# A change to a kernel

A Trainium2 kernel in Tile. Each change is traced through the code before it is run; then its result is given, and at the end why.

## The inputs

From the reference program:

~~~python
D_MODEL = 1024
BATCH = 1
SEQ = 1024
DEPTH = 2
GRID_W = 64
HEAD_DIM = 64
BLOCK = 128
A_HEADS = 8
A_KV = 2
B_HEADS = 8
B_KV = 2
WINDOW = 128
C_HEADS = 16
NA_ROWS = 8
NA_COLS = 16
MEM_LEN = 256
M_HEADS = 4
M_HEAD_DIM = 128
MEM_W = M_HEADS * M_HEAD_DIM
REL_BUCKETS = 32
REL_MAX_DIST = 128
ROPE_THETA = 10000.0
EPS = 1e-6
MIX_EVEN = A_HEADS * HEAD_DIM + B_HEADS * HEAD_DIM + MEM_W
MIX_ODD = C_HEADS * HEAD_DIM + MEM_W
SPLIT_EVEN = [A_HEADS * HEAD_DIM, A_KV * HEAD_DIM, A_KV * HEAD_DIM,
              B_HEADS * HEAD_DIM, B_KV * HEAD_DIM, B_KV * HEAD_DIM,
              MEM_W, MIX_EVEN]
SPLIT_ODD = [C_HEADS * HEAD_DIM, C_HEADS * HEAD_DIM, C_HEADS * HEAD_DIM,
             MEM_W, MIX_ODD]
IN_EVEN = sum(SPLIT_EVEN)
IN_ODD = sum(SPLIT_ODD)
N_EVEN = (DEPTH + 1) // 2
N_ODD = DEPTH // 2
kernel_name = "hybrid_grid_encoder_block"
_drawn_inputs = setup_inputs
def setup_inputs(seed: int = 0) -> dict:
    key = jax.random.key(seed)
    ks = jax.random.split(key, 16)
    f32 = jnp.float32
    nrm = lambda k, shp: jax.random.normal(k, shp, dtype=f32)
    return {
        "x": nrm(ks[0], (BATCH, SEQ, D_MODEL)),
        "mem": nrm(ks[1], (BATCH, MEM_LEN, D_MODEL)),
        "norm_gain": 1.0 + 0.05 * nrm(ks[2], (DEPTH, D_MODEL)),
        "mem_norm_gain": 1.0 + 0.05 * nrm(ks[3], (D_MODEL,)),
        "w_in_even": nrm(ks[4], (N_EVEN, D_MODEL, IN_EVEN)) * D_MODEL ** -0.5,
        "w_out_even": nrm(ks[5], (N_EVEN, MIX_EVEN, D_MODEL)) * MIX_EVEN ** -0.5,
        "q_norm_a": 1.0 + 0.05 * nrm(ks[6], (N_EVEN, HEAD_DIM)),
        "k_norm_a": 1.0 + 0.05 * nrm(ks[7], (N_EVEN, HEAD_DIM)),
        "sink_b": 0.5 * nrm(ks[8], (N_EVEN, B_HEADS)),
        "rel_bias": 0.5 * nrm(ks[9], (REL_BUCKETS, B_HEADS)),
        "w_in_odd": nrm(ks[10], (N_ODD, D_MODEL, IN_ODD)) * D_MODEL ** -0.5,
        "w_out_odd": nrm(ks[11], (N_ODD, MIX_ODD, D_MODEL)) * MIX_ODD ** -0.5,
        "rpb_c": 0.5 * nrm(ks[12], (N_ODD, C_HEADS, 2 * NA_ROWS - 1, 2 * NA_COLS - 1)),
        "w_mem_kv": nrm(ks[13], (DEPTH, D_MODEL, 2 * MEM_W)) * D_MODEL ** -0.5,
        "final_norm_gain": 1.0 + 0.05 * nrm(ks[14], (D_MODEL,)),
    }
def setup_inputs(seed=0):
    import zlib
    import numpy as np
    out = dict(_drawn_inputs(seed))
    spreads = {}
    factors = {'norm_gain': 5.645,
     'mem_norm_gain': 8.0,
     'q_norm_a': 8.0,
     'k_norm_a': 8.0,
     'sink_b': 8.0,
     'rel_bias': 3.356}
    for name, (base, spread) in spreads.items():
        noise = np.random.default_rng([zlib.crc32(name.encode()), seed]).standard_normal(out[name].shape)
        drawn = base * np.exp(spread * noise) if base else spread * noise
        out[name] = __import__('jax').numpy.asarray(drawn.astype(out[name].dtype))
    for name, factor in factors.items():
        out[name] = (out[name] * factor).astype(out[name].dtype)
    return out
~~~

## The kernel

This version passes the check below. Parts that the changes do not touch are left out, as marked.

~~~python
from contextlib import ExitStack, contextmanager
import concourse.bass as bass
import concourse.tile as tile
import numpy as np
from concourse import mybir
F32 = mybir.dt.float32
F32R = mybir.dt.float32r
I32 = mybir.dt.int32
AF = mybir.ActivationFunctionType
OP = mybir.AluOpType
AX = mybir.AxisListType
PSUM = bass.MemoryType.PSUM
DRAM = bass.MemoryType.DRAM
T = 1024
D = 1024
KT = 8
MEM = 256
EPS = 1e-6
NEG = -1e30
UNIT = 4
E_QA, E_KA, E_VA, E_QB, E_KB, E_VB, E_QM, E_G = 0, 4, 5, 6, 10, 11, 12, 16
O_Q, O_K, O_V, O_QM, O_G = 0, 8, 16, 24, 28
TC = dict(schedule_with_timeline_sim=True)
class Trunk:
    def __init__(self, tc, io):
        self.tc = tc
        self.nc = tc.nc
        self.io = io
        self.n = 0
        self.bufs = {}
        self.late = []
    def name(self, base):
        self.n += 1
        return f"{base}_{self.n}"
    def st(self, tag, shape, dtype=F32, bufs=None, pool=None):
        pool = pool or self.ph
        return pool.tile(list(shape), dtype, name=self.name(tag), tag=tag, bufs=bufs or self.bufs.get(tag, 1))
    def ps(self, tag, shape=(128, 512)):
        return self.pp.tile(list(shape), F32, name=self.name(tag), tag="p_" + tag, bufs=self.bufs["p_" + tag])
    def tiny(self, n=16):
        return self.st("st", [128, n], pool=self.base, bufs=6)
    @contextmanager
    def phase(self, name, wsplit, **bufs):
        self.bufs = bufs
        self.wsplit = wsplit
        with self.tc.tile_pool(name=name, bufs=1, reuse_waits="tile") as self.ph, \
                self.tc.tile_pool(name=name + "_ps", bufs=1, space=PSUM, reuse_waits="tile") as self.pp:
            yield
    def copy(self, out, in_, scale=1.0):
        self.nc.scalar.activation(out, in_, AF.Copy, scale=scale)
    def split(self, h, l, src):
        self.copy(h, src)
        self.nc.vector.tensor_tensor(l, src, h, op=OP.subtract)
    def flip(self, outs_ins):
        for o, i in outs_ins:
            self.nc.tensor.transpose(o, i, self.ident)
    def wunit(self, src):
        nc = self.nc
        raw = self.st("wraw", [128, UNIT * 128], pool=self.base, bufs=4)
        nc.sync.dma_start(raw, src)
        h = self.st("wh", [128, UNIT, 128], F32R, pool=self.base, bufs=4)
        l = self.st("wl", [128, UNIT, 128], F32R, pool=self.base, bufs=4)
        hf, lf = (t.rearrange("p a b -> p (a b)") for t in (h, l))
        if self.wsplit[0] == "act":
            self.copy(hf, raw)
        else:
            nc.gpsimd.tensor_scalar(hf, raw, 1.0, 1.0, op0=OP.mult, op1=OP.mult)
        (nc.gpsimd if self.wsplit[1] == "pool" else nc.vector).tensor_tensor(lf, raw, hf, op=OP.subtract)
        return h, l
    def project(self, w, nts, moving, cols, sinks, units=tuple(range(KT // UNIT))):
        nc = self.nc
        acc = [[self.ps("pj") for _ in cols] for _ in nts]
        for u in units:
            ws = [self.wunit(w[nt, :, u * UNIT * 128:(u + 1) * UNIT * 128]) for nt in nts]
            for k in range(UNIT):
                for (h, l), row in zip(ws, acc):
                    for i, (s, m) in enumerate(((h, 0), (h, 1), (l, 0))):
                        for a, (c, n) in zip(row, cols):
                            nc.tensor.matmul(a[:, :n], s[:, k, :], moving(u * UNIT + k, c, n)[m],
                                             start=(u == units[0] and k == 0 and i == 0),
                                             stop=(u == units[-1] and k == UNIT - 1 and i == 2))
        for row, sink in zip(acc, sinks):
            for a, (c, n) in zip(row, cols):
                sink(a, c, n)
    def tokens(self, w, nt, sink, natural=False):
        nc = self.nc
        def moving(kt, c, n):
            if natural:
                r = c // 64
                return tuple(t[kt].rearrange("p (b r c) -> p r b c", b=8, r=16)[:, r:r + n // 64] for t in self.h)
            return tuple(t[kt][:, c:c + n] for t in self.h)
        cols = [(0, 512), (512, 512)]
        if self.bufs["p_pj"] > 1:
            return self.project(w, [nt], moving, cols, [sink])
        ws = [self.wunit(w[nt, :, u * UNIT * 128:(u + 1) * UNIT * 128]) for u in range(KT // UNIT)]
        for c, n in cols:
            a = self.ps("pj")
            for kt in range(KT):
                h, l = ws[kt // UNIT]
                mh, ml = moving(kt, c, n)
                for i, (s, m) in enumerate(((h, mh), (h, ml), (l, mh))):
                    nc.tensor.matmul(a[:, :n], s[:, kt % UNIT, :], m, start=(kt == 0 and i == 0),
                                     stop=(kt == KT - 1 and i == 2))
            sink(a, c, n)
    def rsqrt(self, v, shape):
        nc = self.nc
        ti = self.st("rq_i", shape, I32, pool=self.base, bufs=2)
        y = self.st("rq_y", shape, pool=self.base, bufs=2)
        t = self.st("rq_t", shape, pool=self.base, bufs=2)
        nc.vector.tensor_scalar(ti, v.bitcast(I32), 1, None, op0=OP.arith_shift_right)
        nc.vector.tensor_scalar(y.bitcast(I32), ti, -1, 0x5F3759DF, op0=OP.mult, op1=OP.add)
        for _ in range(3):
            nc.vector.tensor_tensor(t, y, y, op=OP.mult)
            nc.vector.scalar_tensor_tensor(t, t, -0.5, v, op0=OP.mult, op1=OP.mult)
            nc.vector.scalar_tensor_tensor(y, t, 1.5, y, op0=OP.add, op1=OP.mult)
        return y
    def squares(self, srcs):
        for s in srcs:
            n = s.shape[-1]
            sq = self.st("sq", [128, 512])[:, :n]
            self.nc.scalar.activation(sq, s, AF.Square)
            yield sq
    def rstd_rows(self, parts, count, nb):
        nc = self.nc
        ss = self.ps("ss")
        for i, a in enumerate(parts):
            for b in range(nb):
                nc.tensor.matmul(ss[:, b:b + 1], a[:, b * 128:(b + 1) * 128], self.inv_d,
                                 start=(i == 0 and b == 0), stop=(i == count - 1), skip_group_check=True)
        v = self.st("rq_v", [128, nb], pool=self.base, bufs=2)
        nc.vector.tensor_scalar(v, ss[:, :nb], EPS, None, op0=OP.add)
        y = self.rsqrt(v, [128, nb])
        p = self.ps("tr")
        self.flip((p[:, b * 128:(b + 1) * 128], y[:, b:b + 1].to_broadcast([128, 128])) for b in range(nb))
        return p[:, :nb * 128]
    def norm_split(self, src, rows, gain, h, l):
        n = rows.shape[-1]
        hn = self.st("hn", [128, 512])
        self.nc.vector.scalar_tensor_tensor(hn[:, :n], src, self.gain[:, gain:gain + 1], rows,
                                            op0=OP.mult, op1=OP.mult)
        self.split(h, l, hn[:, :n])
    def q_pair(self, w, nt, natural=False):
        nc = self.nc
        q0, q1 = (self.st("q", [128, T], F32R) for _ in range(2))
        def sink(p, c, n):
            self.copy(q0[0:64, c:c + n], p[0:64, :n], 0.125)
            self.copy(q1[64:128, c:c + n], p[64:128, :n], 0.125)
            nc.vector.scalar_tensor_tensor(q0[64:128, c:c + n], p[0:64, :n], 0.125, q0[0:64, c:c + n],
                                           op0=OP.mult, op1=OP.subtract)
            nc.vector.scalar_tensor_tensor(q1[0:64, c:c + n], p[64:128, :n], 0.125, q1[64:128, c:c + n],
                                           op0=OP.mult, op1=OP.subtract)
        self.tokens(w, nt, sink, natural)
        return q0, q1
    def k_pair(self, w, nt, natural=False):
        nc = self.nc
        kh = [self.st("k", [128, T], F32R) for _ in range(2)]
        kl = [self.st("k", [128, T], F32R) for _ in range(2)]
        def sink(p, c, n):
            for i in range(2):
                s = slice(64 * i, 64 * i + 64)
                self.copy(kh[i][s, c:c + n], p[s, :n])
                nc.vector.tensor_tensor(kl[i][s, c:c + n], p[s, :n], kh[i][s, c:c + n], op=OP.subtract)
        self.tokens(w, nt, sink, natural)
        for i in range(2):
            s, o = slice(64 * i, 64 * i + 64), slice(64 - 64 * i, 128 - 64 * i)
            nc.sync.dma_start(kh[i][o, :].bitcast(F32), kh[i][s, :].bitcast(F32))
            nc.sync.dma_start(kl[i][o, :].bitcast(F32), kl[i][s, :].bitcast(F32))
        return [(kh[i], kl[i]) for i in range(2)]
    def pair_tokens(self, w, nts, sinks):
        nc = self.nc
        ws = [[self.wunit(w[nt, :, u * UNIT * 128:(u + 1) * UNIT * 128]) for nt in nts] for u in range(KT // UNIT)]
        for c in (0, 512):
            acc = [self.ps("pj") for _ in nts]
            for kt in range(KT):
                mh, ml = (t[kt][:, c:c + 512] for t in self.h)
                for a, (h, l) in zip(acc, ws[kt // UNIT]):
                    for i, (s, m) in enumerate(((h, mh), (h, ml), (l, mh))):
                        nc.tensor.matmul(a, s[:, kt % UNIT, :], m, start=(kt == 0 and i == 0),
                                         stop=(kt == KT - 1 and i == 2))
            for a, sink in zip(acc, sinks):
                sink(a, c, 512)
    def v_pair(self, w, nt, natural=False):
        sink, v = self.v_sink()
        self.tokens(w, nt, sink, natural)
        return v
    def v_sink(self):
        nc = self.nc
        v = self.st("v", [128, 8, 2, 128], F32R)
        def sink(p, c, n):
            vt = self.st("vt", [128, 512])
            self.copy(vt, p)
            q = self.ps("pj")
            self.flip((q[:, b * 128:(b + 1) * 128], vt[:, b * 128:(b + 1) * 128]) for b in range(4))
            o = v[:, c // 128:c // 128 + 4, :, :]
            qv = q.rearrange("p (b h d) -> p b h d", b=4, h=2)
            self.copy(o[:, :, :, 0:64], qv)
            nc.vector.tensor_tensor(o[:, :, :, 64:128], qv, o[:, :, :, 0:64], op=OP.subtract)
        return sink, v
    def gate(self, w, nt):
        nc = self.nc
        sg = self.st("sg", [128, T])
        def sink(p, c, n):
            nc.scalar.activation(sg[:, c:c + n], p[:, :n], AF.Tanh, scale=0.5)
            nc.vector.scalar_tensor_tensor(sg[:, c:c + n], sg[:, c:c + n], 1.0, p[:, :n], op0=OP.add, op1=OP.mult)
        self.tokens(w, nt, sink)
        return sg
    def gated(self, w, nt, y, dst):
        sg = self.gate(w, nt)
        self.nc.vector.tensor_tensor(y, y, sg, op=OP.mult)
        self.nc.sync.dma_start(dst, y)
    def p_parts(self, tr, n):
        nc = self.nc
        ph = self.st("ph", [128, 512], F32R)
        pl = self.st("pl", [128, 512], F32R)
        self.copy(ph[:, :n], tr[:, :n])
        nc.vector.tensor_tensor(pl[:, :n], tr[:, :n], ph[:, :n], op=OP.subtract)
        return ph[:, :n], pl[:, :n]
    def mem_kv(self, w, mem, dst):
        nc = self.nc
        def moving(kt, c, n):
            return tuple(t[:, kt, :] for t in mem)
        for h in range(4):
            kv = self.st("mkv", [128, 4, MEM], F32R)
            def ksink(p, c, n, kv=kv):
                self.split(kv[:, 0, :], kv[:, 1, :], p[:, :n])
            def vsink(p, c, n, kv=kv):
                vt = self.st("vt", [128, 512])
                self.copy(vt[:, :n], p[:, :n])
                q = self.ps("pj")
                self.flip((q[:, b * 128:(b + 1) * 128], vt[:, b * 128:(b + 1) * 128]) for b in range(2))
                self.split(kv[:, 2, :], kv[:, 3, :], q[:, :MEM])
            for nt, sink in ((h, ksink), (4 + h, vsink)):
                self.project(w, [nt], moving, [(0, MEM)], [sink])
            nc.scalar.dma_start(dst[h], kv.bitcast(F32))
    def mem_q(self, w, nt):
        qh, ql = (self.st("q", [128, T], F32R) for _ in range(2))
        def sink(p, c, n):
            self.split(qh[:, c:c + n], ql[:, c:c + n], p[:, :n])
        self.tokens(w, nt, sink)
        return qh, ql
    def mem_att(self, q, kvd):
        nc = self.nc
        scale = 128.0 ** -0.5
        qh, ql = q
        kv = self.load("mk", kvd, (128, 4, MEM))
        kh, kl = kv[:, 0, :], kv[:, 1, :]
        vh, vl = (kv[:, i, :].rearrange("p (c d) -> p c d", c=2) for i in (2, 3))
        y = self.st("yb", [128, T])
        wide = "p_sa" in self.bufs
        nb = 4 if wide else 2
        for g in range(2):
            pt = self.st("P", [128, 4, MEM])
            st = self.tiny()
            for i in range(0, 4, nb):
                s = self.ps("sa", (128, T)) if wide else self.ps("s")
                for b in range(nb):
                    q = slice((g * 4 + i + b) * 128, (g * 4 + i + b + 1) * 128)
                    o = s[:, b * MEM:(b + 1) * MEM]
                    nc.tensor.matmul(o, qh[:, q], kh, start=True, stop=False)
                    nc.tensor.matmul(o, qh[:, q], kl, start=False, stop=False)
                    nc.tensor.matmul(o, ql[:, q], kh, start=False, stop=True)
                nc.vector.tensor_reduce(st[:, i:i + nb], s.rearrange("p (b k) -> p b k", b=nb), axis=AX.X, op=OP.max)
                nc.vector.tensor_scalar(st[:, 4 + i:4 + i + nb], st[:, i:i + nb], -scale, None, op0=OP.mult)
                for b in range(nb):
                    nc.scalar.activation(pt[:, i + b, :], s[:, b * MEM:(b + 1) * MEM], AF.Exp, scale=scale,
                                         bias=st[:, 4 + i + b:5 + i + b], accum_out=st[:, 8 + i + b:9 + i + b])
                nc.vector.reciprocal(st[:, 12 + i:12 + i + nb], st[:, 8 + i:8 + i + nb])
                for b in range(nb):
                    nc.gpsimd.tensor_scalar(pt[:, i + b, :], pt[:, i + b, :], st[:, 12 + i + b:13 + i + b], 0.5,
                                            op0=OP.mult, op1=OP.mult)
            o = self.ps("pv")
            for c in range(2):
                tr = self.ps("tr")
                self.flip((tr[:, b * 128:(b + 1) * 128], pt[:, b, c * 128:(c + 1) * 128]) for b in range(4))
                ph, pl = self.p_parts(tr, 512)
                nc.tensor.matmul(o, vh[:, c, :], ph, start=(c == 0), stop=False)
                nc.tensor.matmul(o, vh[:, c, :], pl, start=False, stop=False)
                nc.tensor.matmul(o, vl[:, c, :], ph, start=False, stop=(c == 1))
            self.copy(y[:, g * 512:(g + 1) * 512], o)
        return y
    def band_rows(self):
        nc = self.nc
        rb = self.st("rb", [32, 8])
        nc.scalar.dma_start(rb, self.io["rel_bias"])
        oh = self.st("rt1", [128, 512])[:32]
        nc.scalar.dma_start(oh, self.io["c_onehot"])
        mk = self.st("rt2", [128, 512])[:8]
        nc.scalar.dma_start(mk, self.io["c_band"])
        p = self.ps("tr")
        nc.tensor.matmul(p[:8, :], rb, oh, start=True, stop=True)
        ext = self.st("rqn", [128, 512])[:8]
        nc.vector.tensor_tensor(ext, p[:8, :], mk, op=OP.add)
        z = self.dr.tile([8, 128, 512], F32, name="band_rows")
        nc.scalar.dma_start(z, ext[:, None, :].to_broadcast([8, 128, 512]))
        return z
    def window_pair(self, qs, ks, v, kv, band, h0, sink, y):
        nc = self.nc
        kh, kl = ks
        bias = self.st("bias", [128, 2, 384])
        for i in range(2):
            b = band[h0 + i]
            src = bass.AP(tensor=b.tensor, offset=b.offset + 255 - 128, ap=[[511, 128], [1, 384]])
            nc.sync.dma_start(bias[:, i, :], src)
        for g in range(4):
            st = self.tiny(24)
            nm, sm, es, r, d = (st[:, 4 * j:4 * j + 4] for j in range(1, 6))
            pts = []
            o = self.ps("pv")
            ov = o.rearrange("p (h b q) -> p h b q", h=2, b=2)
            spans = []
            for b in range(2):
# ... lines 312 to 315 left out
                spans.append((lo, hi, n))
                s = self.ps("sa", (128, 2, 512))
                pt = self.st("P", [128, 2, 384])
                for i in range(2):
                    q = qs[i][:, blk * 128:(blk + 1) * 128]
                    nc.tensor.matmul(s[:, i, :n], q, kh[:, lo * 128:hi * 128], start=True, stop=False)
                    nc.tensor.matmul(s[:, i, :n], q, kl[:, lo * 128:hi * 128], start=False, stop=True)
                    nc.vector.tensor_tensor_reduce(pt[:, i, :n], s[:, i, :n], bias[:, i, bo:bo + n], op0=OP.add,
                                                   op1=OP.max, scale=1.0, scalar=sink[:, h0 + i:h0 + i + 1],
                                                   accum_out=st[:, 2 * b + i:2 * b + i + 1])
                pts.append(pt)
            nc.vector.tensor_scalar(nm, st[:, 0:4], -1.0, None, op0=OP.mult)
            nc.vector.tensor_tensor(d.rearrange("p (b i) -> p b i", b=2), nm.rearrange("p (b i) -> p b i", b=2),
                                    sink[:, None, h0:h0 + 2].to_broadcast([128, 2, 2]), op=OP.add)
# ... lines 330 to 338 left out
            for b in range(2):
                n = spans[b][2]
                for i in range(2):
                    j = 2 * b + i
                    nc.gpsimd.tensor_scalar(pts[b][:, i, :n], pts[b][:, i, :n], r[:, j:j + 1], 0.5,
                                            op0=OP.mult, op1=OP.mult)
            todo = [(b, c) for b in range(2) for c in range(spans[b][0], spans[b][1])]
            for t in range(0, len(todo), 2):
# ... lines 347 to 359 left out
            for i in range(2):
# ... lines 361 to 363 left out
                nc.vector.tensor_tensor(dst, a, b, op=OP.add)
    def rope_tables(self):
        nc, io = self.nc, self.io
        self.tabs = {}
        for k in "kq":
            g = self.st("g2", [128, 2, 64])
            nc.scalar.dma_start(g, io[f"g_{k}"].to_broadcast([128, 2, 64]))
            self.tabs[k] = []
            for nm, j in (("c_cos", 0), ("c_sin", 1)):
                t = self.st(nm + k, [128, 8, 64])
                nc.scalar.dma_start(t, io[nm])
                nc.vector.scalar_tensor_tensor(t, t, 0.125 if k == "q" else 1.0,
                                               g[:, j:j + 1, :].to_broadcast([128, 8, 64]), op0=OP.mult, op1=OP.mult)
                self.tabs[k].append(t)
    def rope_sink(self, tables, dup, dsts):
        nc = self.nc
        cg, sg = tables
        def sink(p, c, n):
            hf = c // 512
            raw = self.st("raw", [128, 512])
            self.copy(raw, p)
            tk = self.ps("tr")
            self.flip((tk[:, b * 128:(b + 1) * 128], raw[:, b * 128:(b + 1) * 128]) for b in range(4))
            t1 = self.st("rt1", [128, 512])
            ss = self.st("rss", [128, 8])
            nc.scalar.activation(t1, tk, AF.Square)
            nc.vector.tensor_reduce(ss, t1.rearrange("p (a d) -> p a d", d=64), axis=AX.X, op=OP.add)
            nc.vector.tensor_scalar(ss, ss, 1.0 / 64, EPS, op0=OP.mult, op1=OP.add)
            y = self.rsqrt(ss, [128, 8])
            qn = self.st("rqn", [128, 512])
            nc.vector.tensor_tensor(qn.rearrange("p (a d) -> p a d", d=64), tk.rearrange("p (a d) -> p a d", d=64),
                                    y[:, :, None].to_broadcast([128, 8, 64]), op=OP.mult)
            bs = slice(hf * 4, hf * 4 + 4)
            u = self.st("rt2", [128, 512])
            q4, t4, u4 = (x.rearrange("p (b h d) -> p b h d", b=4, h=2) for x in (qn, t1, u))
            nc.gpsimd.tensor_tensor(t4, q4, cg[:, bs, None, :].to_broadcast([128, 4, 2, 64]), op=OP.mult)
            for a in range(4):
                o, i = a * 16, (a ^ 1) * 16
                nc.vector.tensor_tensor(u4[:, :, :, o:o + 16], q4[:, :, :, i:i + 16],
                                        sg[:, bs, None, o:o + 16].to_broadcast([128, 4, 2, 16]), op=OP.mult)
            nc.vector.tensor_tensor(t1, t1, u, op=OP.add)
            parts = [self.st("rp", [128, 4, 2, 2, 64], F32R) for _ in range(2 if dup else 1)]
            if dup:
                ph, pl = parts
                self.copy(ph[:, :, :, 0, :], t4)
                self.copy(ph[:, :, :, 1, :], t4)
                for e in range(2):
                    nc.vector.tensor_tensor(pl[:, :, :, e, :], t4, ph[:, :, :, e, :], op=OP.subtract)
            else:
                ph = parts[0]
                self.copy(ph[:, :, :, 0, :], t4)
                nc.vector.tensor_tensor(ph[:, :, :, 1, :], t4, ph[:, :, :, 0, :], op=OP.subtract)
            def back():
                for j, part in enumerate(parts):
                    for h in range(2):
                        b4 = self.ps("tr")
                        self.flip((b4[:, b * 128:(b + 1) * 128],
                                   part.bitcast(F32)[:, b, h].rearrange("p a d -> p (a d)")) for b in range(4))
                        o = self.st("so", [128, 512], F32R)
                        self.copy(o, b4)
                        nc.sync.dma_start(dsts[h * len(parts) + j][:, c:c + n], o.bitcast(F32))
            self.late.append(back)
            if len(self.late) > 1:
                self.late.pop(0)()
        return sink
    def load(self, tag, src, shape=(128, T)):
        t = self.st(tag, shape, F32R)
        self.nc.sync.dma_start(t.bitcast(F32), src)
        return t
    def global_head(self, q, ks, v, kv, y, p0):
        nc = self.nc
        kh, kl = ks
# ... lines 436 to 464 left out
    def offset_table(self):
        nc = self.nc
        rpb = self.io["rpb_c"]
        t = self.dr.tile([16, 3, 8, 31, 8], F32, name="offsets")
        z = self.st("rt2", [128, 512])[:, :248]
        nc.vector.memset(z, 0.0)
        flat = t.rearrange("h k c d e -> (h k c d e)").rearrange("(p a n) -> p a n", p=128, a=3)
        nc.scalar.dma_start(flat, z[:, None, :].to_broadcast([128, 3, 248]))
        for kb in range(3):
            for c in range(8):
                o = 8 * (kb - 1) - c + 15
                nc.scalar.dma_start(t[:, kb, c, 8:23, :], rpb[:, :, o:o + 8])
        return t
    def near_bias(self, table, h0):
        nc = self.nc
        u = self.st("u", [128, 2, 3, 128])
        for r in range(16):
            src = table[h0:h0 + 2, :, :, 15 - r:31 - r, :].rearrange("h k c d e -> c h k (d e)")
            nc.sync.dma_start(u[r * 8:r * 8 + 8], src)
        bm = self.st("bm", [128, 2, 5, 128])
        for i in range(2):
            nc.gpsimd.tensor_tensor(bm[:, i, 1:4, :], u[:, i], self.cmask[:, 1:4, :], op=OP.add)
            nc.gpsimd.tensor_tensor(bm[:, i, 0, :], u[:, i, 0], self.cmask[:, 0, :], op=OP.add)
            nc.gpsimd.tensor_tensor(bm[:, i, 4, :], u[:, i, 2], self.cmask[:, 4, :], op=OP.add)
        return bm
    def near_head(self, q, ks, v, i, bm, y):
# ... lines 491 to 493 left out
        pts = {}
        acc = [self.ps("pv") for _ in range(2)]
        def values(j):
            b0, b1 = max(0, j - 1), min(8, j + 2)
            tr = self.ps("tr")
            self.flip((tr[:, (b - b0) * 128:(b - b0 + 1) * 128], pts[b][:, (j - b + 1) * 128:(j - b + 2) * 128])
                      for b in range(b0, b1))
            parts = self.p_parts(tr, (b1 - b0) * 128)
            for part in parts:
                for a in range(2):
                    lo, hi = max(b0, 4 * a), min(b1, 4 * a + 4)
                    if lo < hi:
                        nc.tensor.matmul(acc[a][:, (lo - 4 * a) * 128:(hi - 4 * a) * 128], v[:, j, i, :],
                                         part[:, (lo - b0) * 128:(hi - b0) * 128],
                                         start=(part is parts[0] and j == (0, 3)[a]),
                                         stop=(part is parts[1] and j == (4, 7)[a]), skip_group_check=True)
        def close(a):
            bt = self.st("bt", [64, 512])
            self.copy(bt, acc[a][64:128, :])
            nc.vector.tensor_tensor(y[p0:p0 + 64, a * 512:(a + 1) * 512], acc[a][0:64, :], bt, op=OP.add)
        for b in range(8):
            lo, hi = max(0, b - 1), min(8, b + 2)
            n = (hi - lo) * 128
            s = self.ps("s")
            qb = q[:, b * 128:(b + 1) * 128]
            nc.tensor.matmul(s[:, :n], qb, kh[:, lo * 128:hi * 128], start=True, stop=False)
            nc.tensor.matmul(s[:, :n], qb, kl[:, lo * 128:hi * 128], start=False, stop=True)
            pt = self.st("pn", [128, 384])
            st = self.tiny()
# ... lines 523 to 525 left out
            nc.vector.tensor_tensor_reduce(o.rearrange("p (k e) -> p k e", e=128),
                                           s[:, :n].rearrange("p (k e) -> p k e", e=128), bias,
                                           op0=OP.add, op1=OP.max, scale=1.0, scalar=NEG, accum_out=st[:, 0:1])
            nc.vector.tensor_scalar(st[:, 1:2], st[:, 0:1], -1.0, None, op0=OP.mult)
            nc.scalar.activation(o, o, AF.Exp, bias=st[:, 1:2], accum_out=st[:, 2:3])
            nc.vector.reciprocal(st[:, 3:4], st[:, 2:3])
            nc.gpsimd.tensor_scalar(o, o, st[:, 3:4], 0.5, op0=OP.mult, op1=OP.mult)
            pts[b] = pt
            if b:
# ... lines 535 to 538 left out
        close(1)
    def out_project(self, w, ysrc, order, res, done):
        nc = self.nc
        for hf in range(2):
            c0 = hf * 512
            parts = {}
            for u in order:
                for k in range(u * UNIT, (u + 1) * UNIT):
                    yr = self.st("yr", [128, 512])
                    nc.sync.dma_start(yr, ysrc[k][:, c0:c0 + 512])
                    h, l = (self.st("yq", [128, 512], F32R) for _ in range(2))
                    self.split(h, l, yr)
                    parts[k] = (h, l)
            xs = []
            acc = []
            def sink(p, c, n):
                nt = len(xs)
                r = self.st("res", [128, 512])
                nc.sync.dma_start(r, res[nt][:, c0:c0 + 512])
                x = self.st("x", [128, 512])
                nc.vector.tensor_tensor(x, p, r, op=OP.add)
                sq = self.st("sq" if nt else "acc", [128, 512])
                nc.scalar.activation(sq, x, AF.Square)
                if 0 < nt < 7:
                    nc.gpsimd.tensor_tensor(acc[0], acc[0], sq, op=OP.add)
                else:
                    acc.append(sq)
                xs.append(x)
            for nt in range(0, 8, 2):
                self.project(w, [nt, nt + 1], lambda kt, c, n: parts[kt], [(0, 512)], [sink, sink], units=order)
            done(hf, xs, acc)
    def build(self):
        nc, tc, io = self.nc, self.tc, self.io
        with ExitStack() as ctx:
            E = ctx.enter_context
            self.dr = E(tc.tile_pool(name="dr", bufs=1, space=DRAM))
            self.base = E(tc.tile_pool(name="base", bufs=1))
            self.hp = E(tc.tile_pool(name="hp", bufs=1))
            def new_h():
                self.h = [[self.st("H", [128, T], F32R, pool=self.hp, bufs=16) for _ in range(KT)] for _ in range(2)]
            self.ident = self.st("ident", [128, 128], pool=self.base)
            nc.scalar.dma_start(self.ident, io["c_ident"])
            self.gain = self.st("gain", [128, 32], pool=self.base)
            nc.scalar.dma_start(self.gain, io["gains"])
            self.inv_d = self.st("inv_d", [128, 1], pool=self.base)
            nc.vector.memset(self.inv_d, 1.0 / D)
            def dram(n, name, shape=(128, T)):
                return [self.dr.tile(list(shape), F32, name=f"{name}{k}") for k in range(n)]
            yd = [dram(12, f"y{l}_") for l in range(2)]
            memd = dram(2, "memn", (128, KT, MEM))
            kvd = [dram(4, f"kv{l}_", (128, 4, MEM)) for l in range(2)]
            x1d = dram(8, "x1_")
            qd, kd = dram(8, "qa"), dram(4, "ka")
            vd = dram(1, "va", (128, 8, 2, 128))[0]
            we, wo = io["w_e"], io["w_o"]
            with self.phase("prep", ("act", "pool"), p_pj=3, p_tr=3, p_ss=2, vt=2, raw=2, rp=2, so=3, mkv=2, sq=2, hn=2,
                            rt1=2, rt2=2, rqn=2, rss=2):
                mem = [self.st("mem", [128, KT, MEM], F32R, bufs=2) for _ in range(2)]
                outer = self.ph
                with tc.tile_pool(name="start", bufs=1, reuse_waits="tile") as self.ph:
                    xs = [[self.st("x", [128, 512], bufs=16) for _ in range(KT)] for _ in range(2)]
                    for hf in range(2):
                        for kt in range(KT):
                            nc.sync.dma_start(xs[hf][kt], io["xT"][kt, :, hf * 512:(hf + 1) * 512])
                    ms = self.st("m", [128, KT, MEM])
                    nc.scalar.dma_start(ms, io["memT"])
                    new_h()
                    for hf in range(2):
                        c = slice(hf * 512, (hf + 1) * 512)
                        rows = self.rstd_rows(self.squares(xs[hf]), KT, 4)
                        for kt in range(KT):
                            self.norm_split(xs[hf][kt], rows, kt, self.h[0][kt][:, c], self.h[1][kt][:, c])
                    rows = self.rstd_rows(self.squares(ms[:, kt, :] for kt in range(KT)), KT, 2)
                    for kt in range(KT):
                        self.norm_split(ms[:, kt, :], rows, 16 + kt, mem[0][:, kt, :], mem[1][:, kt, :])
                    for d, t in zip(memd, mem):
                        nc.scalar.dma_start(d, t.bitcast(F32))
                with tc.tile_pool(name="rope", bufs=1, reuse_waits="tile") as self.ph:
                    self.rope_tables()
                    vs, v = self.v_sink()
                    self.pair_tokens(we, [E_KA, E_VA], [self.rope_sink(self.tabs["k"], True, kd), vs])
                    nc.sync.dma_start(vd, v.bitcast(F32))
                    for j in range(4):
                        self.tokens(we, E_QA + j, self.rope_sink(self.tabs["q"], False, qd[2 * j:2 * j + 2]))
                        if j == 0:
                            self.mem_kv(io["w_mem0"], mem, kvd[0])
                    while self.late:
                        self.late.pop(0)()
                    band = self.band_rows()
                    offs = self.offset_table()
                self.ph = outer
            with self.phase("l0", ("pool", "dve"), q=4, k=4, mk=1, v=2, P=5, ph=3, pl=3, sg=1, yb=3, bt=2, vt=1, bias=2,
                            p_sa=2, p_tr=2, p_pv=1, p_pj=1):
                self.even(we, qd, kd, vd, kvd[0], band, yd[0])
            with self.phase("out0", ("pool", "dve"), yq=28, yr=3, res=2, x=10, acc=2, hn=2, mkv=1, vt=1, p_ss=1, p_pj=4, p_tr=2):
                def done(hf, xs, acc):
                    if hf == 0:
                        new_h()
                    for kt in range(KT):
                        nc.sync.dma_start(x1d[kt][:, hf * 512:(hf + 1) * 512], xs[kt])
                    rows = self.rstd_rows(acc, 2, 4)
                    for kt in range(KT):
                        c = slice(hf * 512, (hf + 1) * 512)
                        self.norm_split(xs[kt], rows, 8 + kt, self.h[0][kt][:, c], self.h[1][kt][:, c])
                self.out_project(io["w_oe"], yd[0], (2, 0, 1), io["xT"], done)
                mem = [self.load("mem%d" % i, memd[i], (128, KT, MEM)) for i in range(2)]
                self.mem_kv(io["w_mem1"], mem, kvd[1])
            with self.phase("l1", ("pool", "dve"), q=4, k=5, mk=1, v=2, P=2, pn=6, ph=3, pl=3, sg=1, yb=2, bt=2, vt=2,
                            p_s=2, p_tr=2, p_pv=2, p_pj=2):
                self.odd(wo, kvd[1], offs, yd[1])
            with self.phase("out1", ("pool", "dve"), yq=34, yr=4, res=2, x=14, acc=2, sq=1, p_ss=1, p_pj=4, p_tr=2):
                def done(hf, xs, acc):
                    rows = self.rstd_rows(acc, 2, 4)
                    for kt in range(KT):
                        nc.vector.scalar_tensor_tensor(xs[kt], xs[kt], self.gain[:, 24 + kt:25 + kt], rows,
                                                       op0=OP.mult, op1=OP.mult)
                        nc.sync.dma_start(io["out"][kt, :, hf * 512:(hf + 1) * 512], xs[kt])
                self.out_project(io["w_oo"], yd[1], (2, 0, 1), x1d, done)
    def even(self, w, qd, kd, vd, kvd, band, yd):
        nc = self.nc
        sink = self.st("sink", [128, 8])
        nc.sync.dma_start(sink, self.io["sink_b"].to_broadcast([128, 8]))
        va = self.load("v", vd, (128, 8, 2, 128))
        mq = self.mem_q(w, E_QM)
        for j in range(4):
            kv = j // 2
            if j % 2 == 0:
                ka = [self.load("k", kd[kv * 2 + i]) for i in range(2)]
            y = self.st("yb", [128, T])
            for i in range(2):
                q = self.load("q", qd[2 * j + i])
                self.global_head(q, ka, va, kv, y, 64 * i)
            self.gated(w, E_G + j, y, yd[j])
            if j == 3:
                kb = self.k_pair(w, E_KB, True)
                vb = self.v_pair(w, E_VB, True)
                qb = self.q_pair(w, E_QB, True)
            y = self.mem_att(mq, kvd[j])
            if j < 3:
                mq = self.mem_q(w, E_QM + j + 1)
            self.gated(w, E_G + 8 + j, y, yd[8 + j])
        for j in range(4):
            y = self.st("yb", [128, T])
            self.window_pair(qb, kb[j // 2], vb, j // 2, band, 2 * j, sink, y)
            if j < 3:
                qb = self.q_pair(w, E_QB + j + 1, True)
            self.gated(w, E_G + 4 + j, y, yd[4 + j])
    def odd(self, w, kvd, offs, yd):
        nc = self.nc
        self.cmask = self.st("cmask", [128, 5, 128])
        nc.sync.dma_start(self.cmask, self.io["c_near"])
        def qkv(j):
            return self.near_bias(offs, 2 * j), self.k_pair(w, O_K + j), self.v_pair(w, O_V + j), self.q_pair(w, O_Q + j)
        mq = self.mem_q(w, O_QM)
        for h in range(4):
            y = self.mem_att(mq, kvd[h])
            if h < 3:
                mq = self.mem_q(w, O_QM + h + 1)
            else:
                now = qkv(0)
            self.gated(w, O_G + 8 + h, y, yd[8 + h])
        for j in range(8):
            bm, ks, v, q = now
            y = self.st("yb", [128, T])
            for i in range(2):
                self.near_head(q[i], ks[i], v, i, bm, y)
            self.gated(w, O_G + j, y, yd[j])
            if j < 7:
                now = qkv(j + 1)
def _perm():
    t = np.arange(T).reshape(16, 8, 8)
    return t.transpose(1, 0, 2).reshape(-1)
def _constants():
# ... lines 712 to 738 left out
    m = np.zeros((128, 5, 128), bool)
    for i, (b, k) in enumerate(((7, 6), (3, 2), (3, 3), (3, 4), (0, 1))):
        cq, ck = 8 * b + cc, 8 * k + cc
        cs = np.clip(cq - 8, 0, 48)
# ... lines 743 to 745 left out
def _tiles(w):
    k, n = w.shape
    return np.ascontiguousarray(w.reshape(k // 128, 128, n // 128, 128).transpose(2, 1, 0, 3)).reshape(n // 128, 128, -1)
def layout(i):
# ... lines 750 to 762 left out
    d["w_mem0"] = _tiles(a["w_mem_kv"][0])
    d["w_mem1"] = _tiles(a["w_mem_kv"][1])
# ... lines 765 to 771 left out
def kernel(**inputs):
# ... lines 773 to 776 left out
    io = {k: nc.dram_tensor(k, v.shape, mybir.dt.from_np(v.dtype), kind="ExternalInput").ap() for k, v in arrays.items()}
    io["out"] = nc.dram_tensor("out", (8, 128, T), F32, kind="ExternalOutput").ap()
# ... lines 779 to 786 left out
~~~

## The check

Each version is built for the chip and then run in the instruction-level simulator with its race detector on. The run must end, and the outputs must be finite and agree with the reference within bounds. A version can fail by a data race, a semaphore race, a deadlock, NaN or inf, wrong values, a read of memory that it has not written, or a refusal by the build. The simulator fills memory that was never written with NaN and refuses most reads of bytes that still belong to an earlier tile. Tile gives a tile its slot at its first write; tiles of one tag take their slots in the order in which the code first writes them, while other ready work may be reordered; a deadlock over slots is found when the kernel is built.

## Change 1, to the kernel above

~~~diff
--- before.py
+++ after.py
@@ -40,10 +40,10 @@
     def tiny(self, n=16):
         return self.st("st", [128, n], pool=self.base, bufs=6)
     @contextmanager
-    def phase(self, name, wsplit, **bufs):
+    def phase(self, name, wsplit, side="left", **bufs):
         self.bufs = bufs
         self.wsplit = wsplit
-        with self.tc.tile_pool(name=name, bufs=1, reuse_waits="tile") as self.ph, \
+        with self.tc.tile_pool(name=name, bufs=1, reuse_waits="tile", side=side) as self.ph, \
                 self.tc.tile_pool(name=name + "_ps", bufs=1, space=PSUM, reuse_waits="tile") as self.pp:
             yield
     def copy(self, out, in_, scale=1.0):
@@ -134,11 +134,8 @@
         self.flip((p[:, b * 128:(b + 1) * 128], y[:, b:b + 1].to_broadcast([128, 128])) for b in range(nb))
         return p[:, :nb * 128]
     def norm_split(self, src, rows, gain, h, l):
-        n = rows.shape[-1]
-        hn = self.st("hn", [128, 512])
-        self.nc.vector.scalar_tensor_tensor(hn[:, :n], src, self.gain[:, gain:gain + 1], rows,
-                                            op0=OP.mult, op1=OP.mult)
-        self.split(h, l, hn[:, :n])
+        self.nc.vector.scalar_tensor_tensor(src, src, self.gain[:, gain:gain + 1], rows, op0=OP.mult, op1=OP.mult)
+        self.split(h, l, src)
     def q_pair(self, w, nt, natural=False):
         nc = self.nc
         q0, q1 = (self.st("q", [128, T], F32R) for _ in range(2))
@@ -166,19 +163,19 @@
             nc.sync.dma_start(kh[i][o, :].bitcast(F32), kh[i][s, :].bitcast(F32))
             nc.sync.dma_start(kl[i][o, :].bitcast(F32), kl[i][s, :].bitcast(F32))
         return [(kh[i], kl[i]) for i in range(2)]
-    def pair_tokens(self, w, nts, sinks):
-        nc = self.nc
-        ws = [[self.wunit(w[nt, :, u * UNIT * 128:(u + 1) * UNIT * 128]) for nt in nts] for u in range(KT // UNIT)]
-        for c in (0, 512):
-            acc = [self.ps("pj") for _ in nts]
-            for kt in range(KT):
-                mh, ml = (t[kt][:, c:c + 512] for t in self.h)
-                for a, (h, l) in zip(acc, ws[kt // UNIT]):
-                    for i, (s, m) in enumerate(((h, mh), (h, ml), (l, mh))):
-                        nc.tensor.matmul(a, s[:, kt % UNIT, :], m, start=(kt == 0 and i == 0),
-                                         stop=(kt == KT - 1 and i == 2))
-            for a, sink in zip(acc, sinks):
-                sink(a, c, 512)
+    def pair_weights(self, w, nts):
+        return [[self.wunit(w[nt, :, u * UNIT * 128:(u + 1) * UNIT * 128]) for nt in nts] for u in range(KT // UNIT)]
+    def pair_tokens(self, ws, c, sinks):
+        nc = self.nc
+        acc = [self.ps("pj") for _ in sinks]
+        for kt in range(KT):
+            mh, ml = (t[kt][:, c:c + 512] for t in self.h)
+            for a, (h, l) in zip(acc, ws[kt // UNIT]):
+                for i, (s, m) in enumerate(((h, mh), (h, ml), (l, mh))):
+                    nc.tensor.matmul(a, s[:, kt % UNIT, :], m, start=(kt == 0 and i == 0),
+                                     stop=(kt == KT - 1 and i == 2))
+        for a, sink in zip(acc, sinks):
+            sink(a, c, 512)
     def v_pair(self, w, nt, natural=False):
         sink, v = self.v_sink()
         self.tokens(w, nt, sink, natural)
@@ -215,11 +212,11 @@
         self.copy(ph[:, :n], tr[:, :n])
         nc.vector.tensor_tensor(pl[:, :n], tr[:, :n], ph[:, :n], op=OP.subtract)
         return ph[:, :n], pl[:, :n]
-    def mem_kv(self, w, mem, dst):
+    def mem_kv(self, w, mem, dst, *heads):
         nc = self.nc
         def moving(kt, c, n):
             return tuple(t[:, kt, :] for t in mem)
-        for h in range(4):
+        for h in heads:
             kv = self.st("mkv", [128, 4, MEM], F32R)
             def ksink(p, c, n, kv=kv):
                 self.split(kv[:, 0, :], kv[:, 1, :], p[:, :n])
@@ -231,7 +228,7 @@
                 self.split(kv[:, 2, :], kv[:, 3, :], q[:, :MEM])
             for nt, sink in ((h, ksink), (4 + h, vsink)):
                 self.project(w, [nt], moving, [(0, MEM)], [sink])
-            nc.scalar.dma_start(dst[h], kv.bitcast(F32))
+            nc.sync.dma_start(dst[h], kv.bitcast(F32))
     def mem_q(self, w, nt):
         qh, ql = (self.st("q", [128, T], F32R) for _ in range(2))
         def sink(p, c, n):
@@ -591,46 +588,54 @@
             qd, kd = dram(8, "qa"), dram(4, "ka")
             vd = dram(1, "va", (128, 8, 2, 128))[0]
             we, wo = io["w_e"], io["w_o"]
-            with self.phase("prep", ("act", "pool"), p_pj=3, p_tr=3, p_ss=2, vt=2, raw=2, rp=2, so=3, mkv=2, sq=2, hn=2,
-                            rt1=2, rt2=2, rqn=2, rss=2):
+            with self.phase("prep", ("act", "pool"), "right", p_pj=3, p_tr=3, p_ss=2, vt=2, raw=3, rp=3, so=3, mkv=1,
+                            sq=2, rt1=3, rt2=2, rqn=2, rss=3, v=1):
                 mem = [self.st("mem", [128, KT, MEM], F32R, bufs=2) for _ in range(2)]
                 outer = self.ph
-                with tc.tile_pool(name="start", bufs=1, reuse_waits="tile") as self.ph:
-                    xs = [[self.st("x", [128, 512], bufs=16) for _ in range(KT)] for _ in range(2)]
-                    for hf in range(2):
+                with tc.tile_pool(name="start", bufs=1, reuse_waits="tile") as start:
+                    xs = [[self.st("x", [128, 512], pool=start, bufs=16) for _ in range(KT)] for _ in range(2)]
+                    new_h()
+                    def load_half(hf):
                         for kt in range(KT):
                             nc.sync.dma_start(xs[hf][kt], io["xT"][kt, :, hf * 512:(hf + 1) * 512])
-                    ms = self.st("m", [128, KT, MEM])
-                    nc.scalar.dma_start(ms, io["memT"])
-                    new_h()
-                    for hf in range(2):
+                    def norm_half(hf):
                         c = slice(hf * 512, (hf + 1) * 512)
                         rows = self.rstd_rows(self.squares(xs[hf]), KT, 4)
                         for kt in range(KT):
                             self.norm_split(xs[hf][kt], rows, kt, self.h[0][kt][:, c], self.h[1][kt][:, c])
-                    rows = self.rstd_rows(self.squares(ms[:, kt, :] for kt in range(KT)), KT, 2)
+                    load_half(0)
+                    norm_half(0)
+                    ws = self.pair_weights(we, [E_KA, E_VA])
+                    load_half(1)
+                    self.rope_tables()
+                    ms = []
+                    for kt in range(0, KT, 2):
+                        m = self.st("x", [128, 2, MEM], pool=start, bufs=16)
+                        nc.sync.dma_start(m, io["memT"][:, kt:kt + 2, :])
+                        ms += [m[:, 0, :], m[:, 1, :]]
+                    vs, v = self.v_sink()
+                    sinks = [self.rope_sink(self.tabs["k"], True, kd), vs]
+                    self.pair_tokens(ws, 0, sinks)
+                    norm_half(1)
+                    self.pair_tokens(ws, 512, sinks)
+                    nc.sync.dma_start(vd, v.bitcast(F32))
+                    rows = self.rstd_rows(self.squares(ms), KT, 2)
                     for kt in range(KT):
-                        self.norm_split(ms[:, kt, :], rows, 16 + kt, mem[0][:, kt, :], mem[1][:, kt, :])
+                        self.norm_split(ms[kt], rows, 16 + kt, mem[0][:, kt, :], mem[1][:, kt, :])
                     for d, t in zip(memd, mem):
-                        nc.scalar.dma_start(d, t.bitcast(F32))
-                with tc.tile_pool(name="rope", bufs=1, reuse_waits="tile") as self.ph:
-                    self.rope_tables()
-                    vs, v = self.v_sink()
-                    self.pair_tokens(we, [E_KA, E_VA], [self.rope_sink(self.tabs["k"], True, kd), vs])
-                    nc.sync.dma_start(vd, v.bitcast(F32))
-                    for j in range(4):
-                        self.tokens(we, E_QA + j, self.rope_sink(self.tabs["q"], False, qd[2 * j:2 * j + 2]))
-                        if j == 0:
-                            self.mem_kv(io["w_mem0"], mem, kvd[0])
-                    while self.late:
-                        self.late.pop(0)()
-                    band = self.band_rows()
-                    offs = self.offset_table()
-                self.ph = outer
+                        nc.sync.dma_start(d, t.bitcast(F32))
+                for j in range(4):
+                    self.tokens(we, E_QA + j, self.rope_sink(self.tabs["q"], False, qd[2 * j:2 * j + 2]))
+                    if j == 0:
+                        band = self.band_rows()
+                        offs = self.offset_table()
+                    self.mem_kv(io["w_mem0"], mem, kvd[0], j)
+                while self.late:
+                    self.late.pop(0)()
             with self.phase("l0", ("pool", "dve"), q=4, k=4, mk=1, v=2, P=5, ph=3, pl=3, sg=1, yb=3, bt=2, vt=1, bias=2,
                             p_sa=2, p_tr=2, p_pv=1, p_pj=1):
                 self.even(we, qd, kd, vd, kvd[0], band, yd[0])
-            with self.phase("out0", ("pool", "dve"), yq=28, yr=3, res=2, x=10, acc=2, hn=2, mkv=1, vt=1, p_ss=1, p_pj=4, p_tr=2):
+            with self.phase("out0", ("pool", "dve"), yq=28, yr=3, res=2, x=10, acc=2, mkv=1, vt=1, p_ss=1, p_pj=4, p_tr=2):
                 def done(hf, xs, acc):
                     if hf == 0:
                         new_h()
@@ -642,7 +647,7 @@
                         self.norm_split(xs[kt], rows, 8 + kt, self.h[0][kt][:, c], self.h[1][kt][:, c])
                 self.out_project(io["w_oe"], yd[0], (2, 0, 1), io["xT"], done)
                 mem = [self.load("mem%d" % i, memd[i], (128, KT, MEM)) for i in range(2)]
-                self.mem_kv(io["w_mem1"], mem, kvd[1])
+                self.mem_kv(io["w_mem1"], mem, kvd[1], 0, 1, 2, 3)
             with self.phase("l1", ("pool", "dve"), q=4, k=5, mk=1, v=2, P=2, pn=6, ph=3, pl=3, sg=1, yb=2, bt=2, vt=2,
                             p_s=2, p_tr=2, p_pv=2, p_pj=2):
                 self.odd(wo, kvd[1], offs, yd[1])
~~~

### Trace

1. The diff in order.
   - `phase` gains `side`, passed to the SBUF pool only.
   - `norm_split` drops tag `hn` and scales `src` in place.
   - `pair_tokens` splits into `pair_weights` and a per-half `pair_tokens(ws, c, sinks)`.
   - `mem_kv` takes `*heads`; its store moves from the scalar to the sync queue.
   - `prep` is on the right, with `raw=3, rp=3, rt1=3, rss=3, mkv=1, v=1`.
   - Pool `rope` is gone, and `start` holds only tag `x`. Halves are loaded and normalised separately; memory tiles reuse `x`.
   - Tables, V and K work are interleaved; `band_rows` and `offset_table` move to j = 0, and one memory head follows each j.
   - `out0` loses `hn`; its `mem_kv` call names 0 to 3.

2. Do both sides fit together? Bytes per partition follow.
   - `base`: wraw, wh and wl at 4×2048 each = 24576; st 6×96 = 576; ident 512; gain 128; inv_d padded 32; four rsqrt tags of 2×32 = 256. Sum 26080.
   - `hp`: 16×4096 = 65536. `start`: 16×2048 = 32768.
   - `prep`: mem 16384, sq 4096, vt 4096, raw 6144, rp 3×4096 = 12288, so 6144, mkv 4096, rt1 6144, rt2 4096, rqn 4096, rss 96, v 8192, g2 512, four tables 8192, rb 32. Sum 84608.
   - Total 208992. The Trainium skill's SBUF page gives about 208 KiB usable, 212992 bytes. The remainder is 4000 bytes, so it fits narrowly.
   - PSUM: 3 + 3 + 2 = 8 banks, the full count and no more.

3. Does in-place scaling destroy a value still needed? `squares` reads `xs` through ACT before `norm_split` is emitted. In `out0`, `nc.sync.dma_start(x1d[kt]..., xs[kt])` precedes the overwrite, as does the Square in `out_project`. These are reads then a write of one tile, which Tile orders with a semaphore. The operands are `src` in SBUF, `rows` in PSUM and one [128,1] gain, so there is one PSUM tensor input; the output is fp32 SBUF at the same pattern as its input. `split` then reads the scaled value: h = round(src), l = src − h, as before. The residual in DRAM keeps the unscaled x. No use of `hn` remains in the printed code.

4. Do the memory tiles take live slots? First writes of tag `x`: xs[0][0..7] in slots 0–7, xs[1][0..7] in 8–15, then four `[128, 2, MEM]` tiles of 2048 bytes. The first takes the slot of xs[0][0], the fourth that of xs[0][3]. Their last readers are in `norm_half(0)`, emitted before the loads and depending only on `load_half(0)`, the gains and constants. No cycle. Pairs kt = 0,1 up to 6,7 cover all eight. The slice `io["memT"][:, kt:kt + 2, :]` agrees with the old load of [128, 8, 256]. `squares(ms)` sees width 256 and `rstd_rows(..., 2)` returns 256 columns; widths match.

5. Is any H region read before it is written? `norm_half(0)` writes columns 0–511 of all 16 tiles, and `pair_tokens(ws, 0, ...)` reads exactly those. `norm_half(1)` writes 512–1023, then the second call reads them. The memory projection reads `mem`, whose eight kt planes are written before `mem_kv`. The Q projections come after both halves. Every read has its writer first.

6. Can the held weights starve? `pair_weights` makes 2×2 = 4 units, all four slots of `wraw`, `wh` and `wl`. Between it and the second `pair_tokens` come tables, norms and sinks, none calling `wunit`. The next `wunit` is for E_QA; its slot opens when the u = 0 matmuls at kt 3 of half 512 finish. The old unit order `ws[kt // UNIT]` is retained.

7. Does `rp=3` deadlock with deferred `back`? K half 0 writes K0h, K0l and defers. K half 1 writes K1h in the third slot, then K1l needs K0h's slot. `back` for half 0 is emitted after K1l's write, which looks circular. Its transposes depend only on K0 parts, a `tr` slot and `so`, so they are ready work that may move ahead. The `tr` order is tk0, rows1, tk1, then b4: the first b4 takes tk0's slot, the second rows1's, the third tk1's. rows1 ends with `norm_half(1)`; tk1 ends with its Square and `qn`, neither needing `rp`. So K0h frees after two b4 copies and K1l proceeds. Q0's part then takes K0l's slot, freed after four. The rest are one part per sink with at most one older deferred Q part. The suspicion closes on that dependency order.

8. PSUM `pj`: half 0 takes a0, a1 and the V flip q in three slots; half 1's first accumulator takes a0's slot, released after `self.copy(raw, p)`. The next needs a1's, released by `copy(vt, p)`. Two groups never share a bank because every tile is a whole bank, so the PSUM page's `first_mm` hazard is absent. `ss` is used three times over two slots, each released by its `tensor_scalar`.

9. Single-buffered tags. `v` is one tile, filled by two sinks, then stored. `mkv` is written by ksink and vsink, stored, and only then reused by the next head; sync stores wait for those writes. `g2` for q waits for both k multiplications, which precede it. Heads j = 0..3 fill all of kvd[0]; `out0` passes all four for kvd[1].

10. Moved constants work: after Q0, `band_rows` takes `rt1`, `rt2`, `rqn` and one `tr`. All are full-size tiles with partition slices, written by DMA, DVE or, for `tr`, the matmul before being read. Its matmul has fp32 operands `rb`, `oh` on 32 partitions. `offset_table` keeps zero fill before patches, overlapping accesses of one DRAM tile that Tile orders; both results are consumed only in later phases. The sync queue does not order DMA completion, per the Trainium skill's DMA page, so memd, vd, qd, kd and kvd reads need the completion waits Tile draws through those DRAM tiles.

11. Pool lifetimes: `start` on the left closes inside `prep` on the right, and neither outlives its tiles; `self.ph` is `prep` throughout, so `outer` is merely unused. `l0` on the left then covers start's bytes and some of prep's. That reuse rests on Tile's per-tile release tracking across sides; the Trainium skill does not say more, and it is the residual uncertainty.

12. Weighing: no missing writer, cycle or lost value was found. The riskiest new access is the memory load into xs[0]'s slots, closed by `norm_half(0)` being emitted first and by slot release after its last reader. Next come the 4000-byte margin and the right-side pool's reuse by `l0`. The forecast is a pass, with a build refusal or slot deadlock as the remaining alternatives.

Verdict before the run: it passes the check (chance of passing: 83 in 100).

### Result

The version passed the check.

## Why change 1 passed

A near version was refused by the build:

~~~text
ValueError: Not enough space for pool "start" with 40 kb per partition, max_allocated=0 in MemoryType.SB. There was 23.75 kb per partition left
  Pool allocated at kernel.py:598
  line 785, in kernel: Trunk(tc, io).build()
  line 572, in build: with ExitStack() as ctx:
~~~

From that version to this one (the hunks that bear on the fault; one other is left out):

~~~diff
--- before.py
+++ after.py
@@ -135,9 +135,6 @@
         return p[:, :nb * 128]
     def norm_split(self, src, rows, gain, h, l):
-        n = rows.shape[-1]
-        hn = self.st("hn", [128, 512])
-        self.nc.vector.scalar_tensor_tensor(hn[:, :n], src, self.gain[:, gain:gain + 1], rows,
-                                            op0=OP.mult, op1=OP.mult)
-        self.split(h, l, hn[:, :n])
+        self.nc.vector.scalar_tensor_tensor(src, src, self.gain[:, gain:gain + 1], rows, op0=OP.mult, op1=OP.mult)
+        self.split(h, l, src)
     def q_pair(self, w, nt, natural=False):
         nc = self.nc
@@ -592,11 +589,10 @@
             vd = dram(1, "va", (128, 8, 2, 128))[0]
             we, wo = io["w_e"], io["w_o"]
-            with self.phase("prep", ("act", "pool"), "right", p_pj=3, p_tr=3, p_ss=2, vt=2, raw=3, rp=3, so=4, mkv=2,
-                            sq=2, hn=3, rt1=3, rt2=2, rqn=2, rss=3, v=1):
+            with self.phase("prep", ("act", "pool"), "right", p_pj=3, p_tr=3, p_ss=2, vt=2, raw=3, rp=3, so=3, mkv=1,
+                            sq=2, rt1=3, rt2=2, rqn=2, rss=3, v=1):
                 mem = [self.st("mem", [128, KT, MEM], F32R, bufs=2) for _ in range(2)]
                 outer = self.ph
                 with tc.tile_pool(name="start", bufs=1, reuse_waits="tile") as start:
                     xs = [[self.st("x", [128, 512], pool=start, bufs=16) for _ in range(KT)] for _ in range(2)]
-                    ms = self.st("m", [128, KT, MEM], pool=start)
                     new_h()
                     def load_half(hf):
@@ -613,5 +609,9 @@
                     load_half(1)
                     self.rope_tables()
-                    nc.sync.dma_start(ms, io["memT"])
+                    ms = []
+                    for kt in range(0, KT, 2):
+                        m = self.st("x", [128, 2, MEM], pool=start, bufs=16)
+                        nc.sync.dma_start(m, io["memT"][:, kt:kt + 2, :])
+                        ms += [m[:, 0, :], m[:, 1, :]]
                     vs, v = self.v_sink()
                     sinks = [self.rope_sink(self.tabs["k"], True, kd), vs]
@@ -620,7 +620,7 @@
                     self.pair_tokens(ws, 512, sinks)
                     nc.sync.dma_start(vd, v.bitcast(F32))
-                    rows = self.rstd_rows(self.squares(ms[:, kt, :] for kt in range(KT)), KT, 2)
+                    rows = self.rstd_rows(self.squares(ms), KT, 2)
                     for kt in range(KT):
-                        self.norm_split(ms[:, kt, :], rows, 16 + kt, mem[0][:, kt, :], mem[1][:, kt, :])
+                        self.norm_split(ms[kt], rows, 16 + kt, mem[0][:, kt, :], mem[1][:, kt, :])
                     for d, t in zip(memd, mem):
                         nc.sync.dma_start(d, t.bitcast(F32))
~~~

What could most easily have broken is space while `prep` and `start` are both open. The near version asked 40 kb for `start`: sixteen `x` tiles of 2 kb plus `ms` at 8 × 256 × 4 = 8 kb. The message gives 23.75 kb left.

This version loads memory through `m = self.st("x", [128, 2, MEM], pool=start, bufs=16)`, so `start` needs 32 kb. The `prep` counts fall by 12 kb: `hn=3` gone (6), `mkv` 2 to 1 (4), `so` 4 to 3 (2). That leaves 35.75 kb for 32 kb. By this arithmetic (not run), either group alone fails: 40 against 35.75, or 32 against 23.75. The rule, that a pool must fit beside the open pools, comes from the message.

Both savings keep values intact. The four memory tiles take the slots of `xs[0][0]` to `xs[0][3]`, whose last readers are in `norm_half(0)`, emitted earlier and not dependent on the memory loads. In `norm_split`, `src` is overwritten after `squares` read it; in `out0`, after the emitted store to `x1d` and the Square. Tile orders each read before that write. Each H half is normalised before the `pair_tokens` call that reads it. The simulator pass settles nothing about the chip.

The trace in hindsight. The forecast was right. Step 2 decided it with the space sum, and steps 3 to 5 closed the values.

Step 2, "The remainder is 4000 bytes", is false: 35.75 − 32 = 3.75 kb, or 3840 bytes. Step 12 repeats it as "the 4000-byte margin".

Step 7, "K0h frees after two b4 copies", is false: its last readers are the transposes into the second `b4`; the copies read `b4`.

Step 8, "Two groups never share a bank", is false: `rstd_rows` puts four column groups (two for memory) in one `ss` bank. They are safe because only `i == 0 and b == 0` starts, the idiom of the Trainium skill's PSUM page.

The result settles the fit, the slot order and, in the simulator, the reuse across sides left open in step 11.

To carry over. When a change keeps two SBUF pools open together, add the tags of every open pool against the space left; where a tile is removed by in-place scaling or by sharing another tag, check that the old contents have had their last reader.
